# A change to a kernel

A Trainium2 kernel in raw Bass. Each change is traced through the code before it is run; then its result is given, and at the end why.

## The inputs

From the reference program:

~~~python
D_MODEL = 1024
BATCH = 1
SEQ = 512
DEPTH = 1
MEM_LEN = 256
GROUP_WIDTH = D_MODEL // 2
D_MIX = 3 * GROUP_WIDTH
LRU_HEADS = 8
LRU_BLOCK = GROUP_WIDTH // LRU_HEADS
CONV_WIDTH = 4
LRU_C = 8.0
DIFF_HEADS = 4
DIFF_HEAD_DIM = GROUP_WIDTH // DIFF_HEADS
DIFF_QK_DIM = DIFF_HEAD_DIM // 2
MEM_HEADS = 4
MEM_HEAD_DIM = GROUP_WIDTH // MEM_HEADS
Q_BLOCK = 128
N_GROUPS = 4
EXPERTS_PER_GROUP = 8
N_EXPERTS = N_GROUPS * EXPERTS_PER_GROUP
TOP_K = 2
D_EXPERT = 256
EPS = 1e-6
LRU_X_OFF = 0
LRU_G_OFF = LRU_X_OFF + GROUP_WIDTH
DIFF_Q_OFF = LRU_G_OFF + GROUP_WIDTH
DIFF_K_OFF = DIFF_Q_OFF + GROUP_WIDTH
DIFF_V_OFF = DIFF_K_OFF + GROUP_WIDTH
MEM_Q_OFF = DIFF_V_OFF + GROUP_WIDTH
D_IN_PROJ = MEM_Q_OFF + GROUP_WIDTH
kernel_name = 'hymba_rglru_diffattn_hiermoe'
~~~

The reference program's inputs, by name, type and shape:

~~~text
x: float32 [1, 512, 1024]
mem: float32 [1, 256, 1024]
norm1_g: float32 [1, 1024]
w_in: float32 [1, 1024, 3072]
conv_w: float32 [1, 4, 512]
conv_b: float32 [1, 512]
rg_wa: float32 [1, 8, 64, 64]
rg_ba: float32 [1, 512]
rg_wx: float32 [1, 8, 64, 64]
rg_bx: float32 [1, 512]
rg_lambda: float32 [1, 512]
dq_norm_g: float32 [1, 64]
dk_norm_g: float32 [1, 64]
lambda_q1: float32 [1, 64]
lambda_k1: float32 [1, 64]
lambda_q2: float32 [1, 64]
lambda_k2: float32 [1, 64]
diff_head_norm_g: float32 [1, 128]
mem_norm_g: float32 [1024]
w_mem_kv: float32 [1, 1024, 1024]
mq_norm_g: float32 [1, 128]
mk_norm_g: float32 [1, 128]
w_out: float32 [1, 1536, 1024]
norm2_g: float32 [1, 1024]
w_router_group: float32 [1, 1024, 4]
b_router_group: float32 [1, 4]
w_router_expert: float32 [1, 1024, 32]
b_router_expert: float32 [1, 32]
w_expert_gate: float32 [1, 32, 1024, 256]
w_expert_up: float32 [1, 32, 1024, 256]
w_expert_down: float32 [1, 32, 256, 1024]
~~~

## The kernel

This version passes the check below. Parts that the changes do not touch are left out, as marked.

~~~python
from contextlib import ExitStack
import concourse.bass as bass
from concourse import mybir
P = 128
D = 1024
KT = D // P
S = 512
TB = S // P
M = 256
MB = M // P
GW = 512
NF = GW // P
CONV = 4
# ... lines 14 to 16 left out
HD = 128
NG, NE_G = 4, 8
NE = NG * NE_G
FE = 256
EPS = 1e-6
LAM_INIT = 0.2
CAP = 64
ROUNDS = S // CAP
NR = NG + NE
BIG = 2048.0
NEG = -1e30
# ... lines 28 to 34 stand in the diff
ACT = mybir.ActivationFunctionType
AX = mybir.AxisListType.X
INS = ['x', 'mem', 'norm1_g', 'w_in', 'conv_w', 'conv_b', 'rg_wa', 'rg_ba', 'rg_wx', 'rg_bx', 'rg_lambda',
       'dq_norm_g', 'dk_norm_g', 'lambda_q1', 'lambda_k1', 'lambda_q2', 'lambda_k2', 'diff_head_norm_g',
       'mem_norm_g', 'w_mem_kv', 'mq_norm_g', 'mk_norm_g', 'w_out', 'norm2_g',
       'w_router_group', 'b_router_group', 'w_router_expert', 'b_router_expert',
       'w_expert_gate', 'w_expert_up', 'w_expert_down']
def build(nc, a, out):
    tb, mb = range(TB), range(MB)
    mem_units = [(b, hp) for b in tb for hp in range(2)]
    diff_units = [(b, h) for b in tb for h in range(NF)]
    in_order = (2, 3, 4, 5, 0, 1)
    per_head = ('mk', 'mq', 'k', 'q')
    def order_of_work():
# ... lines 49 to 62 left out
        early = [('mk', 0), ('mk', 1), ('mq', 0), ('mq', 1), ('mq', 2), ('mq', 3), ('mv', 0), ('mv', 1)]
# ... lines 64 to 121 left out
    PA = number(tiles)
# ... lines 123 to 148 left out
    PT = number(turns)
# ... lines 150 to 154 left out
    nm = len(mem_units)
    with ExitStack() as ctx:
        def sb(name, shape, dt=F32):
            return ctx.enter_context(nc.sbuf_tensor(name, shape, dt))
        def sem(name):
            return ctx.enter_context(nc.semaphore(name))
        pa = [ctx.enter_context(nc.psum_tensor(f"pa{i}", [P, 512], F32)) for i in range(2)]
        pt = [ctx.enter_context(nc.psum_tensor(f"pt{i}", [P, 512], F32)) for i in range(2)]
        ps = [ctx.enter_context(nc.psum_tensor(f"ps{i}", [P, 512], F32)) for i in range(2)]
        po = [ctx.enter_context(nc.psum_tensor(f"po{i}", [P, 512], F32)) for i in range(2)]
        xn_dram = nc.dram_tensor("xn_scratch", (S, D), F32, kind="Internal").ap()
# ... lines 166 to 182 stand in the diff
        mem_sb = area[:, 3, :].rearrange("p (t d) -> p t d", t=2)
        xs = area[:, 2, :].rearrange("p (t d) -> p t d", t=2)
        k_t, q_t, v_sb = lru[:, 0], lru[:, 1], lru[:, 2]
        e_sb = area[:, 3, :].rearrange("p (u c n) -> p u c n", u=2, c=2)
# ... lines 187 to 199 stand in the diff
        tri = sb("tri", [P, P])
        cmask = sb("cmask", [P, P])
        gates_w = sb("gates_w", [P, 2, NF, P])
        rows = sb("rows", [P, P])
        cols = sb("cols", [P, P])
        gain_in = sb("gain_in", [P, 3, KT])
        lam4 = sb("lam4", [P, 4, QK_DIM])
        lam_s = sb("lam_s", [P, 4])
        wr = sb("wr", [P, KT, NR])
        wr_g = sb("wr_g", [P, KT, NG])
        wr_e = sb("wr_e", [P, KT, NE])
        br = sb("br", [P, NR])
        sp = sb("sp", [P, 10, NF])
# ... lines 213 to 219 left out
        idx_i = sb("idx_i", [P, CAP], I32)
        iota_s = sb("iota_s", [P, CAP])
# ... lines 222 to 225 left out
        def table(*shape):
            n = 1
            for x in shape:
                n *= x
            o = spare[0]
            spare[0] += n
            names = "abcd"[0:len(shape)]
            return memq[:, o:o + n].rearrange(f"p ({' '.join(names)}) -> p {' '.join(names)}",
                                              **{c: x for c, x in zip(names, shape)})
        rt = table(12, TB, 8)
# ... lines 236 to 242 stand in the diff
        idx = sb("idx", [P, UN, 1], U32)
        idy = sb("idy", [P, UN, 1], U32)
# ... lines 245 to 250 stand in the diff
        s_mem = sem("s_mem")
        s_x = [sem(f"s_x{b}") for b in tb]
        s_par = sem("s_par")
        s_g1 = sem("s_g1")
# ... lines 255 to 261 stand in the diff
        pa_done, pt_done, ps_done = sem("pa_done"), sem("pt_done"), sem("ps_done")
        cols_ready = sem("cols_ready")
        in_sum, in_rstd, in_scaled, in_feat = sem("in_sum"), sem("in_rstd"), sem("in_scaled"), sem("in_feat")
        abs_ready, sp_exp, sp_ready, lam_sum, lam_exp, lam_ready = (
            sem(n) for n in ("abs_ready", "sp_exp", "sp_ready", "lam_sum", "lam_exp", "lam_ready"))
        xpad_ready, xc_ready, gelu_ready, sig_ready, a_ready = (
            sem(n) for n in ("xpad_ready", "xc_ready", "gelu_ready", "sig_ready", "a_ready"))
        b2_ready, b_ready, lru_ready = sem("b2_ready"), sem("b_ready"), sem("lru_ready")
        sq_ready, ss_ready, rstd_ready, sc_ready, feat_ready = (
            sem(n) for n in ("sq_ready", "ss_ready", "rstd_ready", "sc_ready", "feat_ready"))
        copied = sem("copied")
        mem_nb, mem_exp, diff_nb, diff_exp, p_ready, pt_ready, pv_done = (
            sem(n) for n in ("mem_nb", "mem_exp", "diff_nb", "diff_exp", "p_ready", "pt_ready", "pv_done"))
        wo_added, x1_stored, sum2, rstd2, scaled2, x2_ready, logits_ready = (
            sem(n) for n in ("wo_added", "x1_stored", "sum2", "rstd2", "scaled2", "x2_ready", "logits_ready"))
        wr_ready, r_exp_in, r_exp_out, sel_ready, cum_read, nr_ready = (
            sem(n) for n in ("wr_ready", "r_exp_in", "r_exp_out", "sel_ready", "cum_read", "nr_ready"))
        xg_loaded = [sem(f"xg_loaded{g}") for g in range(3)]
        res_in = [[sem(f"res_in{b}_{c}") for c in range(2)] for b in tb]
        res_added, out_stored, all_scattered = sem("res_added"), sem("out_stored"), sem("all_scattered")
        carried = [sem("gather_carried"), sem("scatter_carried")]
        xn_stored = [sem(f"xn_stored{b}") for b in tb]
        oh_ready, tab_done, tab_ready = sem("oh_ready"), sem("tab_done"), sem("tab_ready")
# ... lines 285 to 292 stand in the diff
            if k[0] == 'lx':
                return xpad_ready, k[1] + 1
            if k[0] == 'lg':
                return gelu_ready, k[1] + 1
            if k in CP:
# ... lines 298 to 327 left out
        wg_v = a['w_expert_gate'][0].rearrange("e (p k) f -> e p (k f)", k=KT)
        wu_v = a['w_expert_up'][0].rearrange("e (p k) f -> e p (k f)", k=KT)
        wd_v = a['w_expert_down'][0].rearrange("e (p j) n -> e p (j n)", j=2)
# ... lines 331 to 335 left out
        def slot_of(j):
            return (NCH + j) % RING
        def expert_gu(j):
            return ring[:, slot_of(j), 0:2 * KT * FE].rearrange("p (w k f) -> p w k f", w=2, k=KT)
        def expert_d(j):
            return ring[:, slot_of(j), 2 * KT * FE:SLOT].rearrange("p (j n) -> p j n", j=2)
        full = (NE - 3) // UN
        left = NE - full * UN
        def bodies(eng, body):
            for j in range(UN):
                body(j, j, j == 0, False)
            with eng.Fori(1, full) as i:
                e_iter[0] = i
                for j in range(UN):
                    body(i * UN + j, j, False, False)
            for j in range(left):
                body(full * UN + j, j % UN, False, j == left - 1)
        e_iter = [0]
        def all_rounds(eng, round_):
            round_(0)
            eng.wait_ge(nr_ready, 1)
            rounds = eng.value_load(nr_i[0:1, 0:1], min_val=0, max_val=ROUNDS)
# ... lines 358 to 363 stand in the diff
            x_v = a['x'][0].rearrange("(t p) d -> t p d", p=P)
            for b in tb:
                sync.dma_start(x_sb[:, b, :], x_v[b]).then_inc(s_x[b], 16)
                if b == 0:
                    sync.dma_start(gain_in[:, 1, :], a['norm1_g'][0].rearrange("(p k) -> p k", k=KT)).then_inc(s_g1, 16)
            sync.dma_start(chunk('lx'), w_in_v[:, :, 0:512]).then_inc(chunk_in[0], 16)
            o = 0
            for src in (a['conv_w'][0].rearrange("j (f p) -> (j f) p", p=P),
                        a['conv_b'].rearrange("o (f p) -> (o f) p", p=P), a['rg_ba'].rearrange("o (f p) -> (o f) p", p=P),
                        a['rg_bx'].rearrange("o (f p) -> (o f) p", p=P), a['rg_lambda'].rearrange("o (f p) -> (o f) p", p=P)):
                n = src.shape[0]
                sync.dma_start(rows[o:o + n, :], src).then_inc(s_rows, 16)
                o += n
            for c, src in ((C_DQ, a['dq_norm_g']), (C_DK, a['dk_norm_g'])):
                for h in range(2):
                    sync.dma_start(rows[c:c + 1, 64 * h:64 * h + 64], src).then_inc(s_rows, 16)
            for c, src in ((C_DH, a['diff_head_norm_g']), (C_MQ, a['mq_norm_g']), (C_MK, a['mk_norm_g'])):
                sync.dma_start(rows[c:c + 1, :], src).then_inc(s_rows, 16)
            sync.dma_start(mem_sb, a['mem'][0].rearrange("(t p) d -> p t d", p=P)).then_inc(s_mem, 16)
            sync.dma_start(gain_in[:, 0, :], a['mem_norm_g'].rearrange("(p k) -> p k", k=KT)).then_inc(s_par, 16)
            sync.dma_start(gain_in[:, 2, :], a['norm2_g'][0].rearrange("(p k) -> p k", k=KT)).then_inc(s_par, 16)
            sync.dma_start(wr_g[:, :, :], a['w_router_group'][0].rearrange("(p k) g -> p k g", k=KT)).then_inc(s_par, 16)
            sync.dma_start(wr_e[:, :, :], a['w_router_expert'][0].rearrange("(p k) g -> p k g", k=KT)).then_inc(s_par, 16)
            sync.dma_start(br[:, 0:NG], a['b_router_group'].to_broadcast([P, NG])).then_inc(s_par, 16)
            sync.dma_start(br[:, NG:NR], a['b_router_expert'].to_broadcast([P, NE])).then_inc(s_par, 16)
            for n, w in enumerate(('lambda_q1', 'lambda_k1', 'lambda_q2', 'lambda_k2')):
                sync.dma_start(lam4[:, n, :], a[w].to_broadcast([P, QK_DIM])).then_inc(s_par, 16)
            for c, name in enumerate(chunks):
                if c == 0:
                    continue
                if c >= RING:
                    sync.wait_ge(pa_done, chunk_end(c - RING))
                if name in col_of:
                    src = w_in_v[:, :, col_of[name]:col_of[name] + 512]
                elif name in ('mk', 'mv'):
                    o = 0 if name == 'mk' else 512
                    src = w_kv_v[:, :, o:o + 512]
# ... lines 401 to 417 stand in the diff
                for c in range(2):
                    sync.dma_start(res[:, b, c, :], y_v[c, b]).then_inc(res_in[b][c], 16)
            o_v = out[0].rearrange("(t p) d -> t p d", p=P)
            for b in tb:
                sync.wait_ge(res_added, b + 1)
# ... lines 423 to 425 left out
        def _(pool):
            steps = [0]
            def link(ins):
                steps[0] += 1
                ins.then_inc(pool_step, 1)
                pool.wait_ge(pool_step, steps[0])
            link(pool.memset(half_neg[:, :], -0.5))
            link(pool.memset(ident[:, :], 0.0))
            pool.affine_select(out=ident[:, :], in_=ident[:, :], compare_op=ALU.not_equal, fill=1.0,
# ... lines 435 to 473 left out
            for b in tb:
                pool.wait_ge(xn_stored[b], 16)
# ... lines 476 to 478 left out
            def gather(n, j):
# ... lines 480 to 483 left out
                pool.indirect_dma_start(
                    out=xg[0:CAP, g, :], out_offset=None, in_=xn_dram,
                    in_offset=bass.IndirectOffsetOnAxis(ap=idx[0:CAP, j, :], axis=0),
                    bounds_check=S - 1, oob_is_err=False).then_inc(xg_loaded[g], 16)
            def scatter(n, j, u):
                pool.wait_ge(y_copied0, n + 1)
                pool.wait_ge(y_copied1, n + 1)
                carry_waits(n, 1)
                pool.indirect_dma_start(
                    out=y_dram, out_offset=bass.IndirectOffsetOnAxis(ap=idy[0:CAP, j, :], axis=0),
                    in_=y_sb[:, u, :], in_offset=None,
                    bounds_check=2 * S - 1, oob_is_err=False).then_inc(scattered[u], 16)
            def round_(r):
# ... lines 497 to 499 left out
                def expert(e, j, first, last):
                    if not isinstance(e, int) or e + 2 < NE:
                        gather(r * NE + e + 2, (j + 2) % UN)
                    if not first:
                        scatter(r * NE + e - 1, (j - 1) % UN, (j - 1) % 2)
# ... lines 505 to 508 left out
            for u in range(2):
                pool.wait_ge(scattered[u], rounds * (8 * NE))
                pool.tensor_tensor(carrier[0:1, 2 + u:3 + u], half_neg[0:1, 0:1], half_neg[0:1, 0:1], ALU.mult).then_inc(all_scattered, 1)
        @block.scalar
        def _(act_e):
            steps = [0]
            def link(ins):
                steps[0] += 1
                ins.then_inc(act_step, 1)
                act_e.wait_ge(act_step, steps[0])
            def row_squares(n):
                rb = in_order[n]
                if rb >= MB:
                    act_e.wait_ge(s_x[rb - MB], 16)
                    src = x_sb[:, rb - MB, :]
                else:
                    act_e.wait_ge(s_mem, 16)
                    src = mem_sb[:, rb, :]
# ... lines 527 to 535 left out
            def features(k):
# ... lines 537 to 543 left out
                src = pt[PT[k] % 2][:, :].rearrange("p (h t) -> p h t", h=NF)
                sc_ = 1.0 if kind == 'ym' else cols[:, gain_of[kind]:gain_of[kind] + 1]
                act_e.activation(dst[:, :, b * P:(b + 1) * P], src, ACT.Copy, scale=sc_).then_inc(feat_ready, 1)
            def probs(k, n):
                i = PB[k]
                act_e.wait_ge(pt_done, PT[k] + 1)
                if i >= 2:
                    act_e.wait_ge(pv_done, i - 1)
                act_e.activation(p_t[:, i % 2, 0:n], pt[PT[k] % 2][:, 0:n], ACT.Copy).then_inc(pt_ready, 1)
            def tile(k):
                act_e.wait_ge(pa_done, PA[k] + 1)
                src = pa[PA[k] % 2][:, :]
                if k[0] == 'lx':
# ... lines 557 to 559 left out
                    act_e.activation(xpad[:, f % 2, CONV - 1:CONV - 1 + S], src, ACT.Copy).then_inc(xpad_ready, 1)
                elif k[0] == 'lg':
                    act_e.activation(y_t[:, k[1], :], src, ACT.Gelu_apprx_tanh).then_inc(gelu_ready, 1)
                elif k in SM:
                    square(k, src, (pa_done, PA[k] + 1))
                elif k in CP:
                    dst = (mv if k[0] == 'mv' else v_sb)[:, k[1], :]
                    act_e.activation(dst, src, ACT.Copy).then_inc(copied, 1)
            def gate(g, f):
# ... lines 569 to 572 left out
                act_e.activation(dst, ps[n % 2][:, :], ACT.Sigmoid, bias=cols[:, c:c + 1]).then_inc(sig_ready, 1)
            def decay():
                act_e.wait_ge(sp_ready, 1)
                act_e.wait_ge(sig_ready, 2 * NF)
# ... lines 577 to 582 left out
            def mem_exps(u):
                act_e.wait_ge(mem_nb, u + 1)
                if u == 0:
                    act_e.wait_ge(lru_ready, NF)
# ... lines 587 to 592 left out
            def diff_exps(u):
                b, h = diff_units[u]
                n = (b + 1) * P
                for c in range(2):
                    act_e.wait_ge(diff_nb, 2 * u + c + 1)
                    if c == 0:
                        act_e.wait_ge(pt_done, PT[('dt', u - 2) if u >= 2 else ('mt', nm - 2 + u)] + 1)
# ... lines 600 to 603 left out
            def row_squares2(b):
# ... lines 605 to 607 left out
                act_e.activation(cnt[:, 15:16], st_in[:, 0, n:n + 1], ACT.Copy).then_inc(sum2, 1)
            act_e.wait_ge(pads_ready, 1)
            for k in plan:
# ... lines 611 to 635 left out
                if k[0] == 'dt':
                    probs(k, (diff_units[k[1]][0] + 1) * P)
                if k[0] == 'dv':
                    b, h = diff_units[k[1]]
                    if h == NF - 1:
                        square(('yd', b), po[(TB + b) % 2][:, :], (pv_done, nm + k[1] + 1))
                if k[0] == 'xs':
                    row_squares2(k[1])
                if k[0] == 'x2':
                    act_e.wait_ge(scaled2, k[1] + 1)
                    act_e.dma_start(n_v[k[1]], xs2[:, k[1] % 2, :]).then_inc(xn_stored[k[1]], 16)
            act_e.wait_ge(r_exp_in, 1)
# ... lines 648 to 660 stand in the diff
                act_e.wait_ge(y_done, n + 1)
# ... lines 662 to 668 stand in the diff
        def _(pe):
            def bank(banks, uses, freed, k):
                n = uses[k]
                if n >= 2:
                    pe.wait_ge(*freed(n - 2))
                return banks[n % 2]
            def transposes(k, parts, done=pt_done):
                dst = bank(pt, PT, pt_freed, k)
                for src, o in parts:
                    last = pe.transpose(dst[0:src.shape[1], o:o + src.shape[0]], src, ident[0:src.shape[0], 0:src.shape[0]])
                last.then_inc(done, 1)
            def row_turn(n):
                v = xs[:, n % 2, :].rearrange("q (p k) -> q k p", k=KT)
# ... lines 682 to 684 left out
            def tokens(b):
                return slice(M + b * P, M + (b + 1) * P)
            def project(k):
# ... lines 688 to 691 left out
                if name[:2] == 'wo':
                    c, (b, half) = int(name[2]), k[1]
                    y = y_t[:, NF:2 * NF, :] if c == 2 else y_t[:, 0:NF, :]
                    if c == 0:
                        pe.wait_ge(lru_ready, NF)
# ... lines 697 to 706 left out
                for i, (x, y) in enumerate(pairs):
                    last = pe.matmul(dst[:, :], x, y, start=(i == 0), stop=(i == len(pairs) - 1))
                last.then_inc(pa_done, 1)
# ... lines 710 to 717 left out
            def mem_scores(u):
# ... lines 719 to 722 left out
                for i in range(2):
                    last = pe.matmul(dst[:, i * M:(i + 1) * M], mq_t[:, 2 * hp + i, b * P:(b + 1) * P], mk_t[:, 2 * hp + i, :],
                                     start=True, stop=True)
                last.then_inc(ps_done, 1)
            def mem_values(u):
# ... lines 728 to 733 left out
                for i in range(2):
                    h = 2 * hp + i
                    for t in mb:
                        last = pe.matmul(po[b % 2][:, h * HD:(h + 1) * HD], p_t[:, u % 2, (2 * i + t) * P:(2 * i + t + 1) * P],
                                         mv[:, t, h * HD:(h + 1) * HD], start=(t == 0), stop=(t == MB - 1))
                last.then_inc(pv_done, 1)
# ... lines 740 to 748 left out
            def diff_values(u):
# ... lines 750 to 754 left out
                pe.wait_ge(pt_ready, nm + u + 1)
                for t in range(b + 1):
                    last = pe.matmul(po[(TB + b) % 2][:, h * HD:(h + 1) * HD], p_t[:, (nm + u) % 2, t * P:(t + 1) * P],
                                     v_sb[:, t, h * HD:(h + 1) * HD], start=(t == 0), stop=(t == b))
                last.then_inc(pv_done, 1)
# ... lines 760 to 764 left out
            def logits(b):
                pe.wait_ge(x2_ready, 2 * b + 2)
                dst = bank(ps, PS, ps_freed, ('lo', b))
                for i in range(KT):
                    last = pe.matmul(dst[:, 0:NR], x2_t[:, b % 2, i, :], wr[:, i, :], start=(i == 0), stop=(i == KT - 1))
                last.then_inc(ps_done, 1)
            pe.wait_ge(consts, 1)
            for k in plan:
# ... lines 773 to 794 left out
                if k[0] == 'dt':
                    pe.wait_ge(p_ready, k[1] + 1)
                    transposes(k, [(e_sb[:, k[1] % 2, 0, i * P:(i + 1) * P], i * P) for i in range(diff_units[k[1]][0] + 1)])
# ... lines 798 to 806 left out
            for b in tb:
                dst = bank(ps, PS, ps_freed, ('cum', b))
                for c in range(b + 1):
                    last = pe.matmul(dst[:, 0:NE], tri[:, :] if c == b else ones[:, :], sel[:, c, :], start=(c == 0), stop=(c == b))
                last.then_inc(ps_done, 1)
            dst = bank(ps, PS, ps_freed, ('cnt', 0))
# ... lines 813 to 880 stand in the diff
            steps = [0]
            def link(ins):
                steps[0] += 1
                ins.then_inc(dve_step, 1)
                dve.wait_ge(dve_step, steps[0])
            dve.memset(xpad[:, :, 0:CONV], 0.0).then_inc(pads_ready, 1)
            def scale_in(n):
                rb = in_order[n]
                src = x_sb[:, rb - MB, :] if rb >= MB else mem_sb[:, rb, :]
# ... lines 890 to 892 left out
                dve.tensor_scalar(xs[:, n % 2, :], src, st_in[:, 1, n:n + 1], None, ALU.mult).then_inc(in_scaled, 1)
            def gained(dst, k, which, h):
                return dve.tensor_tensor(dst, pt[PT[k] % 2][:, :].rearrange("p (k t) -> p k t", k=4),
                                         gain_in[:, which, 4 * h:4 * h + 4].unsqueeze(2).to_broadcast([P, 4, P]), ALU.mult)
# ... lines 897 to 940 left out
            def convolve(f):
# ... lines 942 to 945 left out
                for j in range(CONV - 1):
                    ins = dve.scalar_tensor_tensor(xc[:, f, :], tap[j], wcol[j], xc[:, f, :], ALU.mult, ALU.add)
                    if j < CONV - 2:
                        link(ins)
                ins.then_inc(xc_ready, 1)
            def inputs():
                dve.wait_ge(xc_ready, NF)
                dve.wait_ge(sig_ready, 2 * NF)
                for f in range(NF):
                    link(dve.tensor_tensor(ix[:, f, :], ix[:, f, :], xc[:, f, :], ALU.mult))
                for f in range(NF):
                    dve.wait_ge(a_ready, f + 1)
                    link(dve.tensor_tensor(xpad[:, f % 2, 0:S], ra[:, f, :], ra[:, f, :], ALU.mult))
                    dve.scalar_tensor_tensor(th[:, f, :], xpad[:, f % 2, 0:S], 1.0, th[:, f, :], ALU.add, ALU.mult).then_inc(b2_ready, 1)
            def recurrence():
                for f in range(NF):
# ... lines 962 to 965 left out
                    dve.tensor_tensor(y_t[:, f, :], xc[:, f, :], y_t[:, f, :], ALU.mult).then_inc(lru_ready, 1)
            def scaled(k, src, scale, g):
# ... lines 968 to 970 left out
                dve.tensor_tensor(sc[:, n % 2, :].rearrange("p (g d) -> p g d", g=g), src[:, :].rearrange("p (g d) -> p g d", g=g),
                                  scale.unsqueeze(2).to_broadcast([P, g, GW // g]), ALU.mult).then_inc(sc_ready, 1)
            def sum_squares(k):
                n, g = SM[k], groups_of[k[0]]
                dve.wait_ge(sq_ready, n + 1)
                dve.tensor_reduce(st[:, 0, n, 0:g], sq[:, n % 2, :].rearrange("p (g d) -> p g d", g=g), AX, ALU.add).then_inc(ss_ready, 1)
# ... lines 977 to 987 left out
            def tile(k):
# ... lines 989 to 992 left out
                elif k in WO:
                    b, half = k[1]
# ... lines 995 to 1029 left out
            def x2_features(b):
                if b >= 2:
                    dve.wait_ge(ps_done, PS[('lo', b - 2)] + 1)
                for h in range(2):
                    k = ('x2', b, h)
                    dve.wait_ge(pt_done, PT[k] + 1)
                    gained(x2_t[:, b % 2, 4 * h:4 * h + 4, :], k, 2, h).then_inc(x2_ready, 1)
            for k in plan:
# ... lines 1038 to 1065 left out
                if k[0] == 'lo':
# ... lines 1067 to 1070 left out
                    dve.tensor_tensor(lg_sb[:, b, :], ps[PS[k] % 2][:, 0:NR], br[:, :], ALU.add).then_inc(logits_ready, 1)
            dve.wait_ge(logits_ready, TB)
# ... lines 1073 to 1080 left out
            dve.tensor_tensor(rt[:, 1, :, 0:NG], lg_sb[:, :, 0:NG], bc(rt[:, 2, :, 0], NG), ALU.subtract).then_inc(r_exp_in, 1)
# ... lines 1082 to 1090 left out
            dve.tensor_tensor(rt[:, 5, :, 0], rt[:, 7, :, 1], rt[:, 7, :, 0], ALU.subtract).then_inc(r_exp_in, 1)
# ... lines 1092 to 1105 left out
            for b in tb:
# ... lines 1107 to 1111 left out
                ins = dve.tensor_tensor(sel[:, b, :].rearrange("p (g e) -> p g e", g=NG), gsel,
# ... lines 1113 to 1115 left out
            ins.then_inc(sel_ready, 1)
            dve.wait_ge(sel_ready, 1)
            link(dve.tensor_copy(tab_r[:, :, :, 0], bc(tok[:, :], NE)))
            link(dve.tensor_copy(tab_r[:, :, :, 1], comb[:, :, :]))
            link(dve.tensor_tensor(tab_r[:, :, :, 2], tab_r[:, :, :, 2], bc(tok[:, :], NE), ALU.add))
            for b in tb:
                n = PS[('cum', b)]
                dve.wait_ge(ps_done, n + 1)
                dve.scalar_tensor_tensor(posm[:, b, :], ps[n % 2][:, 0:NE], 1.0, sel[:, b, :], ALU.add, ALU.mult).then_inc(cum_read, 1)
            dve.wait_ge(cum_read, TB)
            link(dve.tensor_scalar(posm[:, :, :], posm[:, :, :], -1.0, None, ALU.add))
            n = PS[('cnt', 0)]
            dve.wait_ge(ps_done, n + 1)
            link(dve.tensor_reduce(cnt[:, 0:1], ps[n % 2][:, 0:NE], AX, ALU.max))
            link(dve.tensor_scalar(cnt[:, 1:9], iota_s[:, 0:8], float(CAP), cnt[:, 0:1], ALU.mult, ALU.is_lt))
            link(dve.tensor_reduce(cnt[:, 9:10], cnt[:, 1:9], AX, ALU.add))
            dve.tensor_copy(nr_i[:, :], cnt[:, 9:10]).then_inc(nr_ready, 1)
# ... lines 1133 to 1139 stand in the diff
            def x_features(n, u):
# ... lines 1141 to 1188 stand in the diff
            for b in tb:
                for c in range(2):
                    dve.wait_ge(res_in[b][c], 16)
                    ins = dve.tensor_tensor(x_sb[:, b, :], x_sb[:, b, :], res[:, b, c, :], ALU.add)
                    if c == 0:
                        link(ins)
                ins.then_inc(res_added, 1)
# ... lines 1196 to 1210 left out
~~~

## The check

Each version is built for the chip and then run in the instruction-level simulator with its race detector on. The run must end, and the outputs must be finite and agree with the reference within bounds. A version can fail by a data race, a semaphore race, a deadlock, NaN or inf, wrong values, a read of memory that it has not written, or a refusal by the build. The simulator fills memory that was never written with NaN and refuses most reads of bytes that still belong to an earlier tile.

## Change 1, to the kernel above

~~~diff
--- before.py
+++ after.py
@@ -28,7 +28,10 @@
 RING = 3
 SLOT = KT * 2 * FE + 2 * D
 UN = 2 * RING
+PIECES = 3
+TABS = 4
 F32 = mybir.dt.float32
+F32R = mybir.dt.float32r
 I32 = mybir.dt.int32
 U32 = mybir.dt.uint32
 ALU = mybir.AluOpType
@@ -166,17 +169,10 @@
         y_dram = nc.dram_tensor("y_scratch", (2 * S, D), F32, kind="Internal").ap()
         ring = sb("ring", [P, RING, SLOT])
         x_sb = sb("x_sb", [P, TB, D])
-        act_t = sb("act_t", [P, KT * (M + S)])
-        act = act_t[:, :].rearrange("p (k n) -> p k n", k=KT)
-        sq = sb("sq", [P, 2, GW])
-        sc = sb("sc", [P, 2, GW])
-        y_t = sb("y_t", [P, 2 * NF, S])
-        p_t = sb("p_t", [P, 2, S])
         memq = sb("memq", [P, 4096])
         mk_t = memq[:, 0:1024].rearrange("p (h m) -> p h m", h=NF)
         mv = memq[:, 1024:2048].rearrange("p (t v) -> p t v", t=MB)
         mq_t = memq[:, 2048:4096].rearrange("p (h s) -> p h s", h=NF)
-        xpad = sb("xpad", [P, 2, S + CONV])
         area = sb("area", [P, 4, NF * S])
         lru = area[:, :, :].rearrange("p w (f s) -> p w f s", f=NF)
         xc, ra, ix, th = lru[:, 0], lru[:, 1], lru[:, 2], lru[:, 3]
@@ -187,13 +183,12 @@
         flat = area[:, :, :].rearrange("p w n -> p (w n)")
         xg = flat[:, 0:3 * D].rearrange("p (u d) -> p u d", u=3)
         xg_t = flat[:, 3072:4096].rearrange("p (u k s) -> p u k s", u=2, k=KT)
-        silu = flat[0:CAP, 4096:4608].rearrange("p (u f) -> p u f", u=2)
-        h_sb = flat[:, 4608:5120].rearrange("p (u f) -> p u f", u=2)
-        h_t = flat[:, 5120:5376].rearrange("p (u j s) -> p u j s", u=2, j=2)
-        y_sb = flat[0:CAP, 5376:7424].rearrange("p (u d) -> p u d", u=2)
-        xs2 = act_t[:, 0:2048].rearrange("p (u d) -> p u d", u=2)
-        x2_t = act_t[:, 2048:4096].rearrange("p (u k n) -> p u k n", u=2, k=KT)
-        squares = act_t[:, 4096:6144].rearrange("p (u d) -> p u d", u=2)
+        silu = flat[0:CAP, 4096:4352]
+        h_sb = flat[:, 4352:4864].rearrange("p (u f) -> p u f", u=2)
+        h_t = flat[:, 4864:5120].rearrange("p (u j s) -> p u j s", u=2, j=2)
+        y_sb = flat[0:CAP, 5120:7168].rearrange("p (u d) -> p u d", u=2)
+        gu_sum = flat[0:CAP, 7168:7680]
+        gu_low = flat[0:CAP, 7680:8192]
         res = ring[:, 0:2, :].rearrange("p r n -> p (r n)")[:, 0:TB * 2 * D].rearrange("p (b c d) -> p b c d", b=TB, c=2)
         ident = sb("ident", [P, P])
         ones = sb("ones", [P, P])
@@ -236,7 +231,7 @@
         rprod = table(TB, NE)
         sel, comb, posm = table(TB, NE), table(TB, NE), table(TB, NE)
         tab_r = table(TB, NE, 3)
-        onehot = table(2, TB, CAP)
+        onehot = table(2, TABS, TB * CAP)
         rti = sb("rti", [P, 2, TB, 8], U32)
         tab = sb("tab", [P, NE, 3])
         carrier = sb("carrier", [1, 4])
@@ -245,6 +240,22 @@
         gw = sb("gw", [P, UN, 1])
         nr_i = sb("nr_i", [P, 1], I32)
         cnt = sb("cnt", [P, 16])
+        with ExitStack() as early:
+            def sb_early(name, shape):
+                return early.enter_context(nc.sbuf_tensor(name, shape, F32))
+            act_t = sb_early("act_t", [P, KT * (M + S)])
+            y_t = sb_early("y_t", [P, 2 * NF, S])
+            sq = sb_early("sq", [P, 2, GW])
+            sc = sb_early("sc", [P, 2, GW])
+            p_t = sb_early("p_t", [P, 2, S])
+            xpad = sb_early("xpad", [P, 2, S + CONV])
+        act = act_t[:, :].rearrange("p (k n) -> p k n", k=KT)
+        xs2 = act_t[:, 0:2048].rearrange("p (u d) -> p u d", u=2)
+        x2_t = act_t[:, 2048:4096].rearrange("p (u k n) -> p u k n", u=2, k=KT)
+        squares = act_t[:, 4096:6144].rearrange("p (u d) -> p u d", u=2)
+        w_hi = sb("w_hi", [P, PIECES, 2, KT // 2, FE], F32R)
+        w_lo = sb("w_lo", [P, PIECES, 2, KT // 2, FE], F32R)
+        x_hl = sb("x_hl", [P, 2, KT, 2 * CAP], F32R)
         C_CONV, C_CB, C_BA, C_BX, C_LAM, C_DQ, C_DK, C_DH, C_MQ, C_MK, N_ROWS = 0, 16, 20, 24, 28, 32, 33, 34, 35, 36, 37
         gain_of = {'q': C_DQ, 'k': C_DK, 'yd': C_DH, 'mq': C_MQ, 'mk': C_MK}
         groups_of = {'q': 8, 'k': 8, 'yd': 4, 'mq': 4, 'mk': 4, 'ym': 4}
@@ -255,7 +266,11 @@
         s_rows = sem("s_rows")
         s_gw = sem("s_gw")
         chunk_in = [sem(f"chunk_in{c}") for c in range(NCH)]
-        expert_in = [sem(f"expert_in{j}") for j in range(UN)]
+        gate_up_in = [sem(f"gate_up_in{j}") for j in range(UN)]
+        down_in = [sem(f"down_in{j}") for j in range(UN)]
+        hi_ready, lo_ready, piece_used = sem("hi_ready"), sem("lo_ready"), sem("piece_used")
+        x_hi_ready, x_lo_ready, low_ready, sum_ready = (
+            sem(n) for n in ("x_hi_ready", "x_lo_ready", "low_ready", "sum_ready"))
         consts, more_consts = sem("consts"), sem("more_consts")
         pool_step, act_step, dve_step = sem("pool_step"), sem("act_step"), sem("dve_step")
         pads_ready = sem("pads_ready")
@@ -285,8 +300,8 @@
         idx_ready, xt_done, xt_ready = (
             sem(n) for n in ("idx_ready", "xt_done", "xt_ready"))
         scattered = [sem("scattered0"), sem("scattered1")]
-        gu_done, silu_ready, h_ready, ht_done, ht_ready, y_done, y_copied0, y_copied1, round_done = (
-            sem(n) for n in ("gu_done", "silu_ready", "h_ready", "ht_done", "ht_ready", "y_done", "y_copied0",
+        silu_ready, h_ready, ht_done, ht_ready, y_done, y_copied0, y_copied1, round_done = (
+            sem(n) for n in ("silu_ready", "h_ready", "ht_done", "ht_ready", "y_done", "y_copied0",
                              "y_copied1", "round_done"))
         def pa_freed(n):
             k = tiles[n]
@@ -358,6 +373,25 @@
             with eng.Fori(1, ROUNDS) as r:
                 with eng.If(r < rounds):
                     round_(r)
+        def arrived(r, e, j, d, buffers, per_expert):
+            b = (j + d) % buffers
+            per_round = per_expert * len([x for x in range(NE) if x % buffers == b])
+            if isinstance(e, int):
+                return r * per_round + per_expert * ((e + d) // buffers + 1)
+            return r * per_round + (e_iter[0] * (UN // buffers * per_expert) + per_expert * ((j + d) // buffers + 1))
+        def exists(e, d):
+            return not isinstance(e, int) or e + d < NE
+        def gate_up_raw(j, half):
+            k = KT // 2
+            return expert_gu(j)[:, :, half * k:(half + 1) * k, :]
+        def split(eng, r, e, j, d, half, write):
+            if not exists(e, d):
+                return
+            if half == 0:
+                eng.wait_ge(gate_up_in[(j + d) % UN], arrived(r, e, j, d, UN, 32))
+            if not isinstance(e, int) or 2 * (e + d) + half >= PIECES:
+                eng.wait_ge(piece_used, 2 * (r * NE + e) + (2 * d + half - PIECES + 1))
+            write((2 * (j + d) + half) % PIECES, gate_up_raw((j + d) % UN, half))
         block = ctx.enter_context(nc.Block())
         @block.sync
         def _(sync):
@@ -401,17 +435,34 @@
                 else:
                     src = w_out_v[int(name[2])]
                 sync.dma_start(chunk(name), src).then_inc(chunk_in[c], 16)
-            def load(n, e, j):
-                if isinstance(n, int) and n < RING:
+            def row_of(v, e):
+                return v[e] if isinstance(e, int) else v[bass.ds(e, 1)].rearrange("o p n -> (o p) n")
+            w = KT * FE
+            def load_gate_up(r, e, j, d):
+                if not exists(e, d):
+                    return
+                n = e + d
+                if isinstance(r, int) and isinstance(n, int) and n < RING:
                     sync.wait_ge(pa_done, chunk_end(NCH - RING + n))
-                else:
-                    sync.wait_ge(y_done, n - RING + 1)
-                w = KT * FE
-                slot = ring[:, slot_of(j), :]
-                for m, src in enumerate((wg_v, wu_v, wd_v)):
-                    row = src[e] if isinstance(e, int) else src[bass.ds(e, 1)].rearrange("o p n -> (o p) n")
-                    sync.dma_start(slot[:, m * w:(m + 1) * w], row).then_inc(expert_in[j], 16)
-            all_rounds(sync, lambda r: bodies(sync, lambda e, j, first, last: load(r * NE + e, e, j)))
+                elif not isinstance(n, int) or n >= RING:
+                    sync.wait_ge(hi_ready, r * (2 * NE) + n * 2 - (2 * RING - 2))
+                    sync.wait_ge(lo_ready, r * (2 * NE) + n * 2 - (2 * RING - 2))
+                slot = ring[:, slot_of((j + d) % UN), :]
+                for m, v in enumerate((wg_v, wu_v)):
+                    sync.dma_start(slot[:, m * w:(m + 1) * w], row_of(v, n)).then_inc(gate_up_in[(j + d) % UN], 16)
+            def load_down(r, e, j):
+                if not isinstance(e, int) or e >= RING:
+                    sync.wait_ge(y_done, r * NE + e - (RING - 1))
+                sync.dma_start(ring[:, slot_of(j), 2 * w:3 * w], row_of(wd_v, e)).then_inc(down_in[j], 16)
+            def weights(r):
+                if not isinstance(r, int):
+                    sync.wait_ge(y_done, r * NE)
+                load_gate_up(r, 0, 0, 0)
+                def expert(e, j, first, last):
+                    load_gate_up(r, e, j, 1)
+                    load_down(r, e, j)
+                bodies(sync, expert)
+            all_rounds(sync, weights)
             sync.wait_ge(all_scattered, 2)
             y_v = y_dram.rearrange("(c t p) d -> c t p d", c=2, p=P)
             for b in tb:
@@ -648,13 +699,16 @@
             act_e.activation(rt[:, 1, :, 0:NG], rt[:, 1, :, 0:NG], ACT.Exp).then_inc(r_exp_out, 1)
             act_e.wait_ge(r_exp_in, 2)
             act_e.activation(rt[:, 5, :, 0:1], rt[:, 5, :, 0:1], ACT.Exp).then_inc(r_exp_out, 1)
-            def expert(r, e, j, first, last):
-                n = r * NE + e
-                u = j % 2
-                act_e.wait_ge(gu_done, n + 1)
-                act_e.activation(silu[:, u, :], pa[u][0:CAP, 0:FE], ACT.Silu).then_inc(silu_ready, 1)
-                if not first:
-                    y_half(n - 1, (j - 1) % 2)
+            act_e.wait_ge(logits_ready, TB)
+            act_e.wait_ge(pv_done, nm + len(diff_units))
+            for b in tb:
+                act_e.wait_ge(xn_stored[b], 16)
+            def high_bits(i, raw):
+                act_e.activation(w_hi[:, i, :, :, :], raw, ACT.Copy).then_inc(hi_ready, 1)
+            def x_high(n, u):
+                act_e.wait_ge(xt_ready, n + 1)
+                act_e.activation(x_hl[:, u, :, 0:CAP], xg_t[:, u, :, :], ACT.Copy).then_inc(x_hi_ready, 1)
+            def h_features(n, u):
                 act_e.wait_ge(ht_done, n + 1)
                 act_e.activation(h_t[:, u, :, :], ps[0][:, 0:2 * CAP].rearrange("p (j s) -> p j s", j=2), ACT.Copy).then_inc(ht_ready, 1)
             def y_half(n, u):
@@ -662,7 +716,27 @@
                 act_e.wait_ge(scattered[u], n * 8 - 8 * u)
                 act_e.activation(y_sb[:, u, 0:512], po[0][0:CAP, :], ACT.Copy).then_inc(y_copied0, 1)
             def round_(r):
-                bodies(act_e, lambda e, j, first, last: expert(r, e, j, first, last))
+                if not isinstance(r, int):
+                    act_e.wait_ge(piece_used, r * (2 * NE))
+                for p in range(PIECES):
+                    split(act_e, r, 0, 0, p // 2, p % 2, high_bits)
+                x_high(r * NE, 0)
+                def expert(e, j, first, last):
+                    n, u = r * NE + e, j % 2
+                    split(act_e, r, e, j, 1, 1, high_bits)
+                    if not first:
+                        h_features(n - 1, 1 - u)
+                    act_e.wait_ge(piece_used, n * 2 + 2)
+                    act_e.activation(gu_low, pa[u][CAP:2 * CAP, :], ACT.Copy).then_inc(low_ready, 1)
+                    if not last:
+                        x_high(n + 1, 1 - u)
+                    act_e.wait_ge(sum_ready, n + 1)
+                    act_e.activation(silu, gu_sum[:, 0:FE], ACT.Silu).then_inc(silu_ready, 1)
+                    split(act_e, r, e, j, 2, 0, high_bits)
+                    if not first:
+                        y_half(n - 1, 1 - u)
+                bodies(act_e, expert)
+                h_features(r * NE + NE - 1, (NE - 1) % 2)
                 y_half(r * NE + NE - 1, (NE - 1) % 2)
             all_rounds(act_e, round_)
         @block.tensor
@@ -813,68 +887,71 @@
             for c in tb:
                 last = pe.matmul(dst[:, 0:NE], ones[:, :], sel[:, c, :], start=(c == 0), stop=(c == TB - 1))
             last.then_inc(ps_done, 1)
-            def x_turn(r, e, j):
-                n, g = r * NE + e, j % 3
-                pe.wait_ge(xg_loaded[g], gathered(r, e, j))
+            def x_turn(r, e, j, d):
+                n, g = r * NE + e + d, (j + d) % 3
+                pe.wait_ge(xg_loaded[g], arrived(r, e, j, d, 3, 16))
                 pe.wait_ge(xt_ready, n)
                 v = xg[:, g, :].rearrange("q (p k) -> q k p", k=KT)
                 pe.transpose(pt[0][:, 0:P], v[:, 0, :], ident[:, :])
                 for i in range(1, KT):
                     last = pe.transpose(pt[0][:, i * CAP:(i + 1) * CAP], v[0:CAP, i, :], ident[0:CAP, 0:CAP])
                 last.then_inc(xt_done, 1)
-            def down(n, j, u):
+            def h_turn(n, u):
+                pe.wait_ge(h_ready, n + 1)
+                pe.wait_ge(ht_ready, n)
+                v = h_sb[:, u, :].rearrange("q (p j) -> q j p", j=2)
+                pe.transpose(ps[0][:, 0:P], v[:, 0, :], ident[:, :])
+                pe.transpose(ps[0][:, CAP:P], v[0:CAP, 1, :], ident[0:CAP, 0:CAP]).then_inc(ht_done, 1)
+            def down(r, e, j, d):
+                n, j_, u = r * NE + e + d, (j + d) % UN, (j + d) % 2
                 pe.wait_ge(ht_ready, n + 1)
                 pe.wait_ge(y_copied0, n)
                 pe.wait_ge(y_copied1, n)
-                w = expert_d(j)
+                pe.wait_ge(down_in[j_], arrived(r, e, j, d, UN, 16))
+                w = expert_d(j_)
                 for half in range(2):
                     for i in range(2):
                         last = pe.matmul(po[half][0:CAP, :], h_t[:, u, i, :], w[:, i, half * 512:(half + 1) * 512],
                                          start=(i == 0), stop=(i == 1))
                 last.then_inc(y_done, 1)
             def round_(r):
-                for e in range(NE):
-                    t = r * NE + e
-                    pe.wait_ge(oh_ready, t + 1)
-                    pe.wait_ge(tab_ready, t)
-                    for b in tb:
-                        last = pe.matmul(ps[1][0:CAP, 0:3], onehot[:, e % 2, b, :], tab_r[:, b, e, :], start=(b == 0), stop=(b == TB - 1))
+                for g in range(NE // TABS):
+                    pe.wait_ge(oh_ready, r * (NE // TABS) + g + 1)
+                    if not isinstance(r, int) or g >= 2:
+                        pe.wait_ge(tab_ready, r * (NE // TABS) + g - 1)
+                    for q in range(TABS):
+                        o = 3 * q
+                        for b in tb:
+                            last = pe.matmul(ps[g % 2][0:CAP, o:o + 3], onehot[:, g % 2, q, b * CAP:(b + 1) * CAP],
+                                             tab_r[:, b, g * TABS + q, :], start=(b == 0), stop=(b == TB - 1))
                     last.then_inc(tab_done, 1)
-                x_turn(r, 0, 0)
+                x_turn(r, 0, 0, 0)
                 def expert(e, j, first, last_):
-                    n = r * NE + e
-                    u = j % 2
-                    pe.wait_ge(xt_ready, n + 1)
-                    pe.wait_ge(expert_in[j], load_count(r, e, j))
+                    n, u = r * NE + e, j % 2
+                    pe.wait_ge(x_hi_ready, n + 1)
+                    pe.wait_ge(x_lo_ready, n + 1)
                     if not (isinstance(n, int) and n < 2):
-                        pe.wait_ge(h_ready, n - 1)
-                    w = expert_gu(j)
-                    for i in range(KT):
-                        last = pe.matmul(pa[u][0:CAP, :].rearrange("p (w f) -> p w f", w=2), xg_t[:, u, i, :], w[:, :, i, :],
-                                         start=(i == 0), stop=(i == KT - 1))
-                    last.then_inc(gu_done, 1)
+                        pe.wait_ge(sum_ready, n - 1)
+                    out_ = pa[u][:, :].rearrange("p (w f) -> p w f", w=2)
+                    for half in range(2):
+                        pe.wait_ge(hi_ready, n * 2 + half + 1)
+                        pe.wait_ge(lo_ready, n * 2 + half + 1)
+                        piece = (2 * j + half) % PIECES
+                        for i in range(KT // 2):
+                            k = half * (KT // 2) + i
+                            for w in (w_hi, w_lo):
+                                last = pe.matmul(out_, x_hl[:, u, k, :], w[:, piece, :, i, :],
+                                                 start=(k == 0 and w is w_hi), stop=(k == KT - 1 and w is w_lo))
+                        last.then_inc(piece_used, 1)
+                    if not first:
+                        h_turn(n - 1, 1 - u)
                     if not last_:
-                        x_turn(r, e + 1, (j + 1) % UN)
+                        x_turn(r, e, j, 1)
                     if not first:
-                        down(n - 1, (j - 1) % UN, (j - 1) % 2)
-                    pe.wait_ge(h_ready, n + 1)
-                    pe.wait_ge(ht_ready, n)
-                    v = h_sb[:, u, :].rearrange("q (p j) -> q j p", j=2)
-                    pe.transpose(ps[0][:, 0:P], v[:, 0, :], ident[:, :])
-                    pe.transpose(ps[0][:, CAP:P], v[0:CAP, 1, :], ident[0:CAP, 0:CAP]).then_inc(ht_done, 1)
+                        down(r, e, j, -1)
                 bodies(pe, expert)
-                down(r * NE + NE - 1, (NE - 1) % UN, (NE - 1) % 2)
-            def gathered(r, e, j):
-                per = 16 * len([x for x in range(NE) if x % 3 == j % 3])
-                if isinstance(e, int):
-                    return r * per + 16 * (e // 3 + 1)
-                return r * per + (e_iter[0] * (UN // 3 * 16) + 16 * ((j if j else UN) // 3 + 1))
-            def load_count(r, e, j):
-                per = [len([x for x in range(NE) if x % UN == jj]) for jj in range(UN)]
-                if isinstance(e, int):
-                    k = e // UN
-                    return r * (48 * per[j]) + 48 * (k + 1)
-                return r * (48 * per[j]) + (e_iter[0] + 1) * 48
+                h_turn(r * NE + NE - 1, (NE - 1) % 2)
+                down(r, NE - 1, (NE - 1) % UN, 0)
             all_rounds(pe, round_)
         @block.vector
         def _(dve):
@@ -1133,7 +1210,13 @@
             dve.wait_ge(pa_done, PA[('v', TB - 1)] + 1)
             link(dve.memset(h_sb, 0.0))
             dve.memset(xg, 0.0).then_inc(xt_done, 3)
-            def indices(n, e, j):
+            def low_bits(i, raw):
+                dve.tensor_tensor(w_lo[:, i, :, :, :], raw, w_hi[:, i, :, :, :], ALU.subtract).then_inc(lo_ready, 1)
+            def split_low(r, e, j, d, half):
+                if exists(e, d):
+                    dve.wait_ge(hi_ready, 2 * (r * NE + e) + (2 * d + half + 1))
+                split(dve, r, e, j, d, half, low_bits)
+            def indices(e, j):
                 dve.tensor_scalar(idx[0:CAP, j, :], tab[0:CAP, e, 0:1], BIG, None, ALU.add)
                 dve.tensor_scalar(idy[0:CAP, j, :], tab[0:CAP, e, 2:3], BIG, None, ALU.add)
                 dve.tensor_copy(gw[0:CAP, j, :], tab[0:CAP, e, 1:2]).then_inc(idx_ready, 1)
@@ -1141,48 +1224,65 @@
                 dve.wait_ge(xt_done, n + 4)
                 dve.tensor_tensor(xg_t[:, u, :, :], pt[0][:, :].rearrange("p (k s) -> p k s", k=KT),
                                   gain_in[:, 2, :].unsqueeze(2).to_broadcast([P, KT, CAP]), ALU.mult).then_inc(xt_ready, 1)
+            def x_low(n, u):
+                dve.wait_ge(x_hi_ready, n + 1)
+                dve.tensor_tensor(x_hl[:, u, :, CAP:2 * CAP], xg_t[:, u, :, :], x_hl[:, u, :, 0:CAP], ALU.subtract).then_inc(x_lo_ready, 1)
             def y_half(n, u):
                 dve.wait_ge(y_done, n + 1)
                 dve.wait_ge(scattered[u], n * 8 - 8 * u)
                 dve.tensor_copy(y_sb[:, u, 512:1024], po[1][0:CAP, :]).then_inc(y_copied1, 1)
             def round_(r):
+                groups = NE // TABS
                 if not isinstance(r, int):
-                    dve.wait_ge(tab_done, r * NE)
+                    dve.wait_ge(tab_done, r * groups)
+                    for u in range(2):
+                        dve.wait_ge(scattered[u], r * (8 * NE))
                     dve.tensor_scalar(posm[:, :, :], posm[:, :, :], -float(CAP), None, ALU.add).then_inc(round_done, 1)
                     dve.wait_ge(round_done, r)
-                for e in range(NE + 1):
-                    if e < NE:
-                        t = r * NE + e
-                        if e >= 2:
-                            dve.wait_ge(tab_done, t - 1)
-                        dve.tensor_tensor(onehot[:, e % 2, :, :], iota_s[:, :].unsqueeze(1).to_broadcast([P, TB, CAP]),
-                                          posm[:, :, e].unsqueeze(2).to_broadcast([P, TB, CAP]), ALU.is_equal).then_inc(oh_ready, 1)
-                    if e >= 1:
-                        t = r * NE + e - 1
-                        dve.wait_ge(tab_done, t + 1)
-                        dve.tensor_copy(tab[0:CAP, e - 1, :], ps[1][0:CAP, 0:3]).then_inc(tab_ready, 1)
-                dve.wait_ge(tab_ready, r * NE + NE)
-                if not isinstance(r, int):
-                    for u in range(2):
-                        dve.wait_ge(scattered[u], r * (8 * NE))
-                for e in range(3):
-                    indices(r * NE + e, e, e)
+                for g in range(groups + 1):
+                    if g < groups:
+                        if g >= 2:
+                            dve.wait_ge(tab_done, r * groups + g - 1)
+                        for q in range(TABS):
+                            e = g * TABS + q
+                            ins = dve.tensor_tensor(onehot[:, g % 2, q, :].rearrange("p (b s) -> p b s", b=TB),
+                                                    iota_s[:, :].unsqueeze(1).to_broadcast([P, TB, CAP]),
+                                                    posm[:, :, e].unsqueeze(2).to_broadcast([P, TB, CAP]), ALU.is_equal)
+                        ins.then_inc(oh_ready, 1)
+                    if g >= 1:
+                        e = (g - 1) * TABS
+                        dve.wait_ge(tab_done, r * groups + g)
+                        dve.tensor_copy(tab[0:CAP, e:e + TABS, :],
+                                        ps[(g - 1) % 2][0:CAP, 0:3 * TABS].rearrange("p (e c) -> p e c", c=3)).then_inc(tab_ready, 1)
+                    if g == 1:
+                        dve.wait_ge(tab_ready, r * groups + 1)
+                        for e in range(3):
+                            indices(e, e)
+                dve.wait_ge(tab_ready, r * groups + groups)
+                for p in range(PIECES):
+                    split_low(r, 0, 0, p // 2, p % 2)
                 x_features(r * NE, 0)
+                x_low(r * NE, 0)
                 def expert(e, j, first, last):
-                    n = r * NE + e
-                    u = j % 2
+                    n, u = r * NE + e, j % 2
+                    split_low(r, e, j, 1, 1)
                     if not last:
-                        x_features(n + 1, (j + 1) % 2)
+                        x_features(n + 1, 1 - u)
+                    dve.wait_ge(low_ready, n + 1)
+                    dve.tensor_tensor(gu_sum, pa[u][0:CAP, :], gu_low, ALU.add).then_inc(sum_ready, 1)
+                    if not last:
+                        x_low(n + 1, 1 - u)
                     dve.wait_ge(silu_ready, n + 1)
-                    dve.scalar_tensor_tensor(h_sb[0:CAP, u, :], silu[:, u, :], gw[0:CAP, j, :], pa[u][0:CAP, FE:2 * FE],
+                    dve.scalar_tensor_tensor(h_sb[0:CAP, u, :], silu, gw[0:CAP, j, :], gu_sum[:, FE:2 * FE],
                                              ALU.mult, ALU.mult).then_inc(h_ready, 1)
+                    split_low(r, e, j, 2, 0)
                     if not first:
-                        y_half(n - 1, (j - 1) % 2)
-                    if isinstance(e, int) and e + 3 >= NE:
+                        y_half(n - 1, 1 - u)
+                    if not exists(e, 3):
                         return
                     if not isinstance(e, int) or e + 3 >= UN:
                         dve.wait_ge(scattered[1 - u], n * 8 - 8 - 8 * (1 - u))
-                    indices(n + 3, e + 3, (j + 3) % UN)
+                    indices(e + 3, (j + 3) % UN)
                 bodies(dve, expert)
                 y_half(r * NE + NE - 1, (NE - 1) % 2)
             all_rounds(dve, round_)
~~~

### Trace

1. The diff in order.
   - Constants `PIECES = 3`, `TABS = 4`, `F32R`.
   - `act_t`, `sq`, `sc`, `y_t`, `p_t`, `xpad` move into an `early` stack that closes. `w_hi`, `w_lo`, `x_hl` (F32R) come after it.
   - `silu`, `h_sb`, `h_t`, `y_sb` move inside `flat`; `gu_sum`, `gu_low` are new there. `onehot` grows to `table(2, TABS, TB * CAP)`.
   - `expert_in` becomes `gate_up_in`/`down_in`; `gu_done` goes; `hi_ready`, `lo_ready`, `piece_used`, `x_hi_ready`, `x_lo_ready`, `low_ready`, `sum_ready` arrive.
   - New helpers `arrived`, `exists`, `split`. Sync loads gate/up one expert ahead.
   - ScalarE makes the high parts, VectorE the low parts, TensorE multiplies F32R pieces into all 128 partitions of `pa[u]`.
   - Tables go four experts at a time into `ps[g % 2]`.

2. Space. Early bytes per partition: 24576 + 16384 + 4096 + 4096 + 4096 + 4128 = 57376. The new three: `w_hi` 3·2·4·256·4 = 24576, `w_lo` 24576, `x_hl` 2·8·128·4 = 8192, sum 57344. The peak does not grow. `flat`: `silu` ends at 4352, `h_sb` 4864, `h_t` 5120, `y_sb` 7168, `gu_sum` 7680, `gu_low` 8192 = 4·2048, exact. Tables in `memq`: 384+128+384+384+2048 = 3328 of 4096 from the start value of `spare`, which is left out; it must be at most 768.

3. Does the overlay race with early readers? `w_hi` covers `act_t`. Before the first piece ScalarE waits `logits_ready, TB`, `pv_done, nm + len(diff_units)` (8+16, one per values call) and every `xn_stored`. Logits imply TensorE finished `x2_t`, the `xs2` transposes and the `wo` projections; the stores from `xs2` have landed. `w_lo` covers `y_t`, `sq`, `sc`; VectorE waits `hi_ready`, so it inherits those waits. `x_hl` covers `p_t` and most of `xpad`; `pv_done` ends `p_t`. `gu_low` and `gu_sum` lie in the old `e_sb`, whose transposes precede `pv_done`. Ordered.

4. Pieces, in numbers. Piece 2e+half goes to slot `(2 * (j + d) + half) % PIECES`; UN = 6 adds 12, a multiple of 3, so slots agree in the loop. Pieces 0, 1, 2 come first; at expert e ScalarE makes 2e+3, then 2e+4. At e=0, piece 3 waits `piece_used` ≥ 2+(−1)=1: piece 0 consumed. Piece 4 waits 2. At e=10, piece 23 waits 21 and piece 24 waits 22, the counts for pieces 20 and 21. At e=30 the d=1 half makes piece 63 and d=2 is refused by `exists`. TensorE needs `hi_ready` and `lo_ready` 2n+half+1; pieces 2e and 2e+1 were made at e−2 and e−1. A new round restarts at slot 0 although 64 is not a multiple of 3: ScalarE first waits `piece_used, r * (2 * NE)`, and VectorE's `hi_ready` wait follows that. No slot is overwritten early.

5. Raw weights. `gate_up_in` gets 2·16 per load and `arrived` asks 32·((e+d)//6+1). For e=6i+j the dynamic form gives the same, and j=0, d=−1 gives i loads for `down_in`, correct. A half-1 piece has no arrival wait; its half-0 was awaited earlier on the same engine. Slot reuse: gate/up n waits hi and lo 2n−4, both halves of n−3. Down e waits `y_done` e−2, expert e−3. For n<3 in later rounds neither branch fires, but `sync.wait_ge(y_done, r * NE)` stands before. First loads in round 0 wait `chunk_end`, and down e follows its gate/up wait. Sharing a semaphore between in-flight DMAs can mislead waits, the Trainium skill warns; here the reload six experts later depends on the earlier full count, so it does not.

6. Can the new order deadlock? At expert e TensorE does matmul e, `h_turn(e-1)`, `x_turn(e+1)`, `down(e-1)`. `h_turn` needs `h_ready` n, from VectorE's expert e−1. VectorE at e wants `xt_done` n+5 before `low_ready`; `x_turn` needs only gather e+1 and `xt_ready` n+1, already given. ScalarE then gets `ht_done` n and `piece_used` 2n+2, gives `low_ready`; VectorE gives `sum_ready`; ScalarE's `x_high(n+1)` needs only `xt_ready` n+2, given before. Sync waits for y of e−3 at expert e, which is behind all engines. Last trip: ScalarE calls `h_features` and `y_half` after `bodies`, matching TensorE's trailing turn and `down`. No cycle.

7. The gate/up arithmetic. Columns 0:64 of `x_hl` are high, 64:128 low; each k multiplies by `w_hi` and `w_lo`; one start, one stop, output two runs of 256 within one bank. `gu_low` takes partitions 64:128 and the sum gives (xh+xl)(wh+wl). The low parts are subtracted from the raw float32 data, so any rounding of the high copy is compensated. VectorE reads one PSUM input; its two-SBUF operations all start in partition 0, hence one quadrant. The subtract uses at most three free dimensions.

8. Buffers around it. `pa[u]` is rewritten after `sum_ready` n−1, and the sum followed `low_ready`: both readers done, and they never read the bank together. `gu_low` overwrite follows the `sum_ready` n wait; `silu` overwrite follows `ht_done` n, hence `h_ready` n. `gu_sum` overwrite follows `silu_ready` n. `h_sb[u]` overwrite is behind `low_ready`, hence behind `ht_done` n. `x_hl[1-u]` is rewritten after `piece_used` 2n+2. `xg_t` is reused after `x_hi_ready`. Same-engine reads of `gu_sum` and `xg_t` pass through ScalarE semaphores.

9. Tables. Group g waits `oh_ready` 8r+g+1; for g≥2 `tab_ready` 8r+g−1 frees the same `ps` bank. In a later round g=0 waits 8r−1, group 6 of the last round, also `ps[0]`. Does `h_turn` in `ps[0]` clash with a table read? `h_ready` comes after VectorE's `tab_ready` wait for all 8 groups. Each start clears the bank's written bits but, as the Trainium skill says, not data; the previous q has already finished, so nothing is lost. `onehot` reuse waits `tab_done`. `indices` for experts 0..2 run after group 0 (experts 0..3) and, in later rounds, after all scatters.

10. First reads. `x_hl`, both weight pieces, `gu_low[0:64]` and `gu_sum[0:64]` are written in full first; the 128-partition transposes still see `h_sb` and `xg` zeroed by memset. No unwritten byte is found.

11. Weighing. The riskiest access is the F32R overlay, closed by the four waits ahead of `high_bits`. Left uncertain are the unseen start of `spare` and how the builder treats F32R operands and early handles after release; nothing printed contradicts them. The forecast is that the version passes.

Verdict before the run: it passes the check (chance of passing: 77 in 100).

### Result

The version passed the check.

## Why change 1 passed

A near version failed with a data race:

~~~text
RaceCondition: Single-core race (core 0)
WRITE(w_hi) without proper synchronization with prior op READ(act_t) that updates xn_stored2 to 16, but this WRITE only waited on xn_stored2 >= 0. The prior op is SDMA packets on HWDGE queue of Activation (qActDynamicHW) engines 0,1,2,3,4,5,6,7,8,9,10,11,12,13,14,15 (#2 on engine 0).
Prior Instruction I-1897 : ACT DMACopy wait:S[scaled2]>=3 out=[dt.float32@xn_scratch_set+262144:[[1024, 128], [1, 1024]]] in=[dt.float32@act_t_set:[[6144, 128], [1, 1024]]] queue=qActDynamicHW mode=Copy oob_is_err=True cce_op=AluOpType.bypass single_packet=False ant_dge_precooked=True  update:S[xn_stored2]+=16
[cut]
~~~

From that version to this one:

~~~diff
--- before.py
+++ after.py
@@ -702,4 +702,6 @@
             act_e.wait_ge(logits_ready, TB)
             act_e.wait_ge(pv_done, nm + len(diff_units))
+            for b in tb:
+                act_e.wait_ge(xn_stored[b], 16)
             def high_bits(i, raw):
                 act_e.activation(w_hi[:, i, :, :, :], raw, ACT.Copy).then_inc(hi_ready, 1)
@@ -919,7 +921,7 @@
                         pe.wait_ge(tab_ready, r * (NE // TABS) + g - 1)
                     for q in range(TABS):
-                        o = 16 * (g % 2) + 3 * q
+                        o = 3 * q
                         for b in tb:
-                            last = pe.matmul(ps[1][0:CAP, o:o + 3], onehot[:, g % 2, q, b * CAP:(b + 1) * CAP],
+                            last = pe.matmul(ps[g % 2][0:CAP, o:o + 3], onehot[:, g % 2, q, b * CAP:(b + 1) * CAP],
                                              tab_r[:, b, g * TABS + q, :], start=(b == 0), stop=(b == TB - 1))
                     last.then_inc(tab_done, 1)
@@ -1249,8 +1251,8 @@
                         ins.then_inc(oh_ready, 1)
                     if g >= 1:
-                        o, e = 16 * ((g - 1) % 2), (g - 1) * TABS
+                        e = (g - 1) * TABS
                         dve.wait_ge(tab_done, r * groups + g)
                         dve.tensor_copy(tab[0:CAP, e:e + TABS, :],
-                                        ps[1][0:CAP, o:o + 3 * TABS].rearrange("p (e c) -> p e c", c=3)).then_inc(tab_ready, 1)
+                                        ps[(g - 1) % 2][0:CAP, 0:3 * TABS].rearrange("p (e c) -> p e c", c=3)).then_inc(tab_ready, 1)
                     if g == 1:
                         dve.wait_ge(tab_ready, r * groups + 1)
~~~

`w_hi` is allocated after the `early` stack closes, on the bytes that held `act_t`; the message confirms it by pairing WRITE(w_hi) with READ(act_t). The last user of those bytes is easy to miss because it is a DMA: `act_e.dma_start(n_v[k[1]], xs2[:, k[1] % 2, :])`, where `xs2` is columns 0:2048 of `act_t`. ScalarE issues both that store and the `high_bits` writes, but issue order does not end the transfer: the Trainium skill's DMA page makes the full semaphore count the sign that a DMA's data has landed.

`logits_ready` and `pv_done` cover engine work. Neither is incremented by the store, and no work behind them waits for the stores of b = 2 and 3, so they can be reached while those two still read.

The near version had just those two waits. Its message names I-1897, the store of b = 2 (scratch offset 262144 = 2·128·1024), and says the write "only waited on xn_stored2 >= 0". This version adds `for b in tb:` with `act_e.wait_ge(xn_stored[b], 16)` ahead of the first `high_bits`, so all four stores complete first. `w_lo` inherits this through `hi_ready`. The rule is in the message and the skill page; the run says nothing of the chip.

The trace in hindsight. The forecast was right. Step 3 decided it: it put `w_hi` on `act_t` and required "every `xn_stored`" so that the stores from `xs2` have landed, which is the cause the near run shows. The piece counts (21 and 22 at e=10), the load counts, the 57376 and 57344 bytes and the table waits recount correctly.

Step 11 miscounts: "closed by the four waits ahead of `high_bits`". Six run there: `logits_ready`, `pv_done` and four on `xn_stored`; the `y_t`, `p_t` and `xpad` part of the overlay rests on the first two.

Step 2 rested on the unprinted start of `spare`, and step 3's claim about the `wo` projections partly on left-out plan lines. The pass settles, for the simulator, that the tables fit and that the builder accepts the F32R operands and the released handles.

To carry over. When a new SBUF tensor is placed on released bytes, list the DMAs that still read the old tensor and see that each one is proved complete, for instance by a wait on its completion semaphore, before a compute engine's first write, even where the writing engine issued those DMAs itself.
